# A change to a kernel

A Trainium2 kernel in raw Bass. Each change is traced through the code before it is run; then its result is given, and at the end why.

## The inputs

From the reference program:

~~~python
D_MODEL = 1024
BATCH = 1
SEQ = 512
DEPTH = 2
HEAD_DIM = 64
A_HEADS = 4
B_HEADS = 6
C_Q_HEADS = 6
C_KV_HEADS = 2
C_GROUP = C_Q_HEADS // C_KV_HEADS
A_W = A_HEADS * HEAD_DIM
B_W = B_HEADS * HEAD_DIM
C_W = C_Q_HEADS * HEAD_DIM
C_KV_W = C_KV_HEADS * HEAD_DIM
Q_BLOCK = 128
BAND_BLOCK = 128
SWA_WINDOW = 128
DILATED_PATTERNS = ((128, 1), (512, 4), (2048, 16))
ROPE_THETA = 10000.0
RMS_EPS = 1e-6
SPLIT_SIZES = (A_W, A_W, A_W, A_HEADS, A_W,
               B_W, B_W, B_W, B_W,
               C_W, C_KV_W, C_KV_W, C_W,
               D_MODEL, D_MODEL, D_MODEL)
IN_COLS = sum(SPLIT_SIZES)
N_MEM = 256
A_QK_DIM = 64
A_V_DIM = 2 * A_QK_DIM
A_QK_COLS = A_HEADS * 2 * A_QK_DIM
A_WIDTH = A_HEADS * A_V_DIM
POOL_WINDOWS = (2, 4, 8, 16)
POOL_GROUPS = len(POOL_WINDOWS)
POOL_GROUP_DIM = (D_MODEL // 2) // POOL_GROUPS
POOL_WIDTH = POOL_GROUPS * POOL_GROUP_DIM
EVEN_IN = 2 * A_QK_COLS + A_WIDTH + POOL_WIDTH
EVEN_MIX = A_WIDTH + POOL_WIDTH
X_HEADS = 4
def setup_inputs(seed=0):
    out = dict(first_inputs(seed))
    for name, value in second_inputs(seed + 1).items():
        if name != "x":
            out[name + "_2"] = value
    return out
def setup_inputs(seed=0):
    import zlib
    import numpy as np
    out = dict(_drawn_inputs(seed))
    spreads = {}
    factors = {'sinks': 8.0,
     'mem_norm_g_2': 8.0,
     'norm_xattn_g_2': 8.0,
     'final_norm_g_2': 7.882,
     'lambda_q1_2': 3.095,
     'lambda_k1_2': 8.0,
     'subln_g_2': 4.844,
     'norm_mlp_g_2': 2.921}
    for name, (base, spread) in spreads.items():
        noise = np.random.default_rng([zlib.crc32(name.encode()), seed]).standard_normal(out[name].shape)
        drawn = base * np.exp(spread * noise) if base else spread * noise
        out[name] = __import__('jax').numpy.asarray(drawn.astype(out[name].dtype))
    for name, factor in factors.items():
        out[name] = (out[name] * factor).astype(out[name].dtype)
    return out
~~~

## The kernel

This version passes the check below. Parts that the changes do not touch are left out, as marked.

~~~python
import numpy as np
import concourse.bass as bass
from concourse import mybir
F32 = mybir.dt.float32
F32R = mybir.dt.float32r
ACT = mybir.ActivationFunctionType
ALU = mybir.AluOpType
AX = mybir.AxisListType.X
NEG = -1.0e30
EPS = 1e-6
NRAW, NHI, NLO, NTMP, NTMX = 4, 4, 3, 5, 4
NCUT = 2
# ... lines 13 to 23 left out
def halves(a, n=8):
    return tuple((a + 128 * i, a + 128 * i + 64) for i in range(n))
def chunk(name, layer, rows, cols):
    return tuple((name, layer, r, c) for c in cols for r in rows)
def pair(name, layer, c0, c1=None, fa=False):
    c = [(c0, c0 + 64), (c0 + 128, c0 + 192) if c1 is None else (c1, c1 + 64)]
    blocks = [(name, q) for q in c] + ([("fa", (0, 0))] if fa else [])
    return [tuple((n, layer, r, q) for r in halves(512 * i, 4) for n, q in blocks) for i in range(2)]
# ... lines 32 to 85 left out
        if k is None or k in met:
# ... lines 87 to 103 left out
def schedule(T, A, plan, apart=()):
# ... lines 105 to 110 left out
    dry = plan is None
# ... lines 112 to 138 left out
    if not dry:
# ... lines 140 to 143 left out
    def fetch(j, *after):
        if dry or j >= len(plan):
# ... lines 146 to 149 left out
    def fetch_cut(j, k):
        if dry:
# ... lines 152 to 155 left out
    def split_cut(j, k):
        if dry:
# ... lines 158 to 164 left out
    def round_hi(j):
        if dry:
# ... lines 167 to 170 left out
    def rest_lo(j):
        if dry:
# ... lines 173 to 177 left out
    def ahead(i):
        if dry:
# ... lines 180 to 186 left out
    class Weight:
        def __init__(self, c):
            i = self.i = W["n"]
            W["n"] += 1
            used.append(c)
            if not dry:
                assert plan[i] == c
            ahead(i)
        def ready(self, n=0):
            if self.i < NCUT and n < 4:
                return [("lo", (self.i, 0))]
            return [("lo", self.i)]
        def hi(self, b, n=1):
            return (whi[:, 0, :] if dry else W["hi"][self.i])[:, 128 * b:128 * (b + n)]
        def lo(self, b, n=1):
            return (wlo[:, 0, :] if dry else W["lo"][self.i])[:, 128 * b:128 * (b + n)]
        def whole(self, low):
            return (wlo if low else whi)[:, 0, :] if dry else W["lo" if low else "hi"][self.i]
        def done(self, tile):
            if not dry:
                HI.give(W["hi"][self.i], tile)
                give_lo(W["lo"][self.i], tile)
            ahead(W["n"] - 1)
    def own(c):
        i = W["n"]
        W["n"] += 1
        used.append(c)
        mine.add(i)
        return i
# ... lines 216 to 264 left out
    def flush():
        batch = late[:]
        late.clear()
        for f in batch:
            f()
    def drain():
        while late:
            flush()
# ... lines 273 to 284 left out
    def finish(bank, p, evac):
        flush()
# ... lines 287 to 308 left out
    def gemm_tm(src, chunks, evac, nt=4):
        w = [Weight(c) for c in chunks]
# ... lines 311 to 341 left out
    def run(gen):
        for _ in gen:
            pass
    def square(src, after, n=512, scale=1.0):
# ... lines 346 to 348 left out
    def stats(sq, after, n=4, out=None, inv=1.0 / 1024, eps=EPS):
# ... lines 350 to 359 left out
    def diagonal(col, after, n=4):
# ... lines 361 to 451 left out
    def attention(units, done_pair):
# ... lines 453 to 470 left out
        def weigh(u):
            s, n = u["s"], u["id"]
            far, ffree = blocks.take()
            kh = u["cols"] // 128
# ... lines 475 to 513 left out
        for r in range(last + 2):
# ... lines 515 to 531 left out
            flush()
# ... lines 533 to 546 left out
            flush()
# ... lines 548 to 555 left out
            flush()
            if len(now) == 2:
                yield
                flush()
# ... lines 560 to 625 left out
    def branch(l, gcols, nk, slots, wname, rows, sink_):
        for m in range(0, 8, 2):
            box = []
            for d in range(2):
                w = Weight(chunk("w_in", l, halves(0), [(gcols + 128 * (m + d), gcols + 128 * (m + d) + 64)]))
                yield from gemm_fm(P0, w, parts8(), gate_evac(box))
            w = Weight(chunk(wname, l, rows, halves(128 * m, 2)))
# ... lines 633 to 646 left out
    def split_into(dst, m, src, after, give=None, read=None):
# ... lines 648 to 693 left out
    def WI(l, c, c2=None):
        return Weight(chunk("w_in", l, halves(0), [(c, c + 64 if c2 is None else c2)]))
    for l in range(2):
# ... lines 697 to 723 left out
        def values_A():
            w = [Weight(c) for c in pair("w_in", l, VA, fa=True)]
# ... lines 726 to 776 left out
        def gens_C(tok):
# ... lines 778 to 784 left out
            yield from branch(l, GA, 2, [0, 1], "w_br_a", halves(0, 2), into_M(True))
        def gens_D():
            for i in range(3):
                yield from gemm_fm(P0, WI(l, ZC + 64 * i, ZC + 64 * (i + 3)), parts8(), to_silu(i, ztok))
            yield from branch(l, GB, 3, [2, 3, 4], "w_br_b", halves(0, 3), into_M(False))
        def units(kind, tok, npair, q, k, v):
            out = []
            groups = ((0, 1), (2, 3)) if kind == "sink" else ((0, 1), (2,), (3,))
            for pr in range(npair):
                for group in groups:
# ... lines 795 to 801 left out
                    u = dict(kind=kind, parts=parts, cols=at, pair=pr, first=group[0] == 0,
# ... lines 803 to 820 left out
        run(gens_A())
        flush()
# ... lines 823 to 844 left out
        run(branch(l, GC, 3, [5, 0, 1], "w_br_c", crow, into_P1))
        flush()
# ... lines 847 to 863 left out
        for m in range(8):
            w = Weight(chunk("w_out", l, halves(0), halves(128 * m, 1)))
            run(gemm_fm(P1, w, parts8(), ev(m)))
# ... lines 867 to 957 left out
    def even_in():
        for i in range(2, 4):
            w = Weight(chunk("ab_w_in", 0, halves(0), halves(512 + 128 * i, 1)))
# ... lines 961 to 966 left out
    for i in range(2):
        w = Weight(chunk("ab_w_in", 0, halves(0), halves(512 + 128 * i, 1)))
        run(gemm_fm(P0, w, parts8(), to_rows(1.0, kE[:, i, :], tok, ("k", i))))
# ... lines 970 to 973 left out
    def queries(i):
        w = Weight(chunk("ab_w_in", 0, halves(0), halves(128 * i, 1)))
# ... lines 976 to 1005 left out
    def project(g):
        w = Weight(chunk("ab_w_in", 0, halves(0), halves(1536 + 128 * g, 1)))
# ... lines 1008 to 1020 left out
    run(prep)
    mcol, mrow, lamt = K["mcol"], K["mrow"], K["lam"]
    run(queries(0))
    waiting.pop(3)()
    def fill_E():
        yield from queries(1)
        yield from values_E(1)
        w = Weight(tuple(("pool_w", g, (0, 64), (0, 64)) for g in range(4)))
# ... lines 1029 to 1049 left out
    def split_kv(l, free):
# ... lines 1051 to 1059 left out
        for h in range(4):
# ... lines 1061 to 1064 left out
            cols = slice(512 * c, 512 * c + 512)
            part(vhi[l][2 * j + c], T["VMR"][:, j, cols], VM[:, j, cols], [("v", 4 * c + i) for i in range(4)])
# ... lines 1067 to 1069 left out
    def kv(l, before=None):
        kvt = kvtok[l]
        for h in range(4):
            while before and not all("T" in u for u in before[2 * h:2 * h + 2]):
                yield
            for i in (2 * h, 2 * h + 1):
                w = Weight(chunk("xattn_wkv", l, halves(0), halves(128 * i, 1)))
# ... lines 1077 to 1088 left out
    for h in range(4):
        for group in ((0, 1), (2,), (3,)):
            parts = [((0, 128, 0), (128, 256, 1))[i] if len(group) == 2 else (0, 128 * (i + 1), i) for i in group]
            eun.append(dict(
                kind="mix", parts=parts, cols=sum(n for _, n, _ in parts), pair=h, first=group[0] == 0,
# ... lines 1094 to 1145 left out
    def wo_E(m):
        w = Weight(chunk("ab_w_out", 0, halves(0), halves(128 * m, 1)))
# ... lines 1148 to 1151 left out
    for _ in range(4):
        next(early[2])
        flush()
    for k in range(3):
        assert P1.tok[k] is not None
        for g in early:
            next(g)
            flush()
    drain()
    assert all(P1.tok)
    for g in early:
        run(g)
    cuts = split_kv(0, [k for _, f in blocks.idle + grouped.idle for k in f])
    for m in range(3, 8):
        for _ in range(2):
            next(cuts, None)
        run(wo_E(m))
    run(cuts)
    row_end()
    def mixed(name, i, rows, scale, gname, src):
# ... lines 1172 to 1174 left out
        for m in range(8):
            w = Weight(chunk(name, i, rows, halves(128 * m, 1)))
# ... lines 1177 to 1180 left out
    def cross(l, gname):
# ... lines 1182 to 1186 left out
        def qs(h):
            for d in range(2):
                i = 2 * h + d
                w = Weight(chunk("xattn_wq", l, halves(0), halves(128 * i, 1)))
# ... lines 1191 to 1205 left out
        run(qs(0))
        flush()
# ... lines 1208 to 1271 left out
        def main():
            n = len(un)
            if l == 1:
                for i in range(n + 2):
# ... lines 1276 to 1280 left out
                    flush()
# ... lines 1282 to 1286 left out
                    flush()
                return
            for i in range(n + 2):
# ... lines 1290 to 1295 left out
                flush()
# ... lines 1297 to 1302 left out
                flush()
# ... lines 1304 to 1308 left out
        def wo(m):
            w = Weight(chunk("xattn_wo", l, halves(0), halves(128 * m, 1)))
# ... lines 1311 to 1313 left out
        steps = {2: ["gain 0"], 3: ["add 0"], 4: ["high 0", "gain 1"], 5: ["low 0", "add 1"], 6: ["high 1", "gain 2"],
                 7: ["low 1", "add 2"]}
# ... lines 1316 to 1335 left out
            drive(main(), fill(), 25, 6, lead=6)
        if open_:
            open_.append(wo(order[2]))
            for _ in range(6):
                next(open_[2])
        for n in range(8):
            run(open_[n] if n < len(open_) else wo(order[n]))
            combine(*steps.get(n, []))
        row_end()
    T4R, T4F = T["E3R"], T["E3"]
    ttok, tsum = [None] * 4, [None] * 4
    def combine(*work):
        for w in work:
            what, k = w.split()
            k = int(k)
            u = tsum[k]
            both, hi, lo = wide(T4F[:, 8 + 2 * k:10 + 2 * k, :]), T4R[:, 2 * k:2 * k + 2, :], T4R[:, 8 + 2 * k:10 + 2 * k, :]
            if what == "gain":
                u.t, free = TMP.take()
                u.id = emit("gain", t=u.t, free=free, after=u.x, x=X[:, k, :], col=gcol(u.gain, k)).id
            elif what == "add":
                emit("combine", t=u.t, of=u.id, x=X[:, k + 4, :], col=gcol(u.gain, k + 4), T=both,
                     read=("x_values", ids["x_values"]))
                TMP.give(u.t, ("combined", u.id))
            elif what == "high":
                u.h = emit("split_hi", dst=wide(hi), src=both, after=("combined", u.id), read=None).id
            else:
                emit("split_lo", of=u.h, dst=wide(lo), src=both, hi=wide(hi))
                ttok[k] = [("split_lo", u.h)]
    def moving(b):
        if b[0] == "B":
            r, n = int(b[1]) - 1, 256 * (int(b[2]) - 1)
            return lambda k: (P0.hi[:, 4 * r + k, n:n + 256], P0.lo[:, 4 * r + k, n:n + 256], P0.tok[4 * r + k])
        i = {"T1": 0, "T3": 1, "T2": 2, "T4": 3}[b]
        def block(k):
            r, n = 2 * k + i // 2, 256 * (i % 2)
            return T4R[:, r, n:n + 256], T4R[:, 8 + r, n:n + 256], ttok[k]
        return block
    prods = [0]
    def product(bank, w, b0, by, start, free):
        key = "product", prods[0]
        prods[0] += 1
        factor = moving(by)
        for k in range(4):
            mh, ml, ready = factor(k)
            emit("mm", out=bank[:, 0:256], sh=w.hi(b0 + k), sl=w.lo(b0 + k), mh=mh, ml=ml, first=start and k == 0,
                 end=k == 3, free=free if k == 0 else [], need=w.ready() + ready, tile=key if k == 3 else None,
                 again=True)
            tick()
        return key
    def mlp(l, nxt):
        def relu(t, src, ready, slot, free=(), read=None):
            s = emit("relu", t=t, src=src, ready=ready, row=N.row, free=list(free))
            split_into(P1, slot, t, ("relu_square", s.id), give=t, read=read)
            return "relu", s.id
        def first_tile(i, w):
            def evac(bank, p):
                t, free = TMP.take()
                return relu(t, bank, [p], i, free)
            return gemm_fm(P0, w, parts8(), evac)
        def second_tile(c, m, w, d):
            def evac(bank, p):
                o = "add_x", emit("add_x", x=X[:, m, :], bank=bank, p=p).id
                if c == 7:
                    nxt(m, o)
                return o
            return gemm_fm(P1, w, [(4 * d + k, 4 * (c % 2) + k) for k in range(4)], evac, last=d == 1)
        def second(c, m0=0):
            for m in range(m0, 8, 2):
                w = Weight(chunk("mlp_w2", l, halves(512 * c, 4), halves(128 * m, 2)))
                for d in range(2):
                    yield from second_tile(c, m + d, w, d)
        def by_halves():
            w = [Weight(chunk("mlp_w2", l, halves(512 * 7, 4), halves(128 * m, 2))) for m in range(0, 8, 2)]
            for half in range(2):
                for m in range(8):
                    def evac(bank, p, m=m):
                        o = "add_x", emit("add_x", x=X[:, m, 256 * half:256 * half + 256], bank=bank[:, 0:256], p=p).id
                        nxt(half, m, o)
                        return o
# ... lines 1416 to 1430 stand in the diff
        if l == 0:
            mfree = [k for i in range(8) for k in kvtok[1]["v", i]]
            pfree = [k for _, f in turned.idle for k in f]
        else:
            mfree = [k for ap, f in PTS.idle if ap is pairs[1] for k in f]
            pfree = [k for ap, f in PTS.idle if ap is pairs[0] for k in f]
        tfree = [k for _, f in TB.idle for k in f]
        MHs, MLs = Ring([]), Ring([])
        for i in range(2):
            MHs.give(T["MH"][:, 4 * i:4 * i + 4, :].rearrange("p a b -> p (a b)"), *mfree)
            MLs.give(T["ML"][:, 4 * i:4 * i + 4, :].rearrange("p a b -> p (a b)"), *mfree)
        S1H, S1L = Ring([]), Ring([])
        S1H.give(PTbR[:, 0, :], *pfree)
        S1L.give(PTbR[:, 1, :], *pfree)
        S1 = Tb[:, 2, :]
        W["borrowed"], W["back"] = wide(TbR[:, 0:2, :]), None
        if not dry:
            LO.give(W["borrowed"], *tfree)
        banks = SB.idle[1:], OB.idle, PTP.idle
        SB.idle, OB.idle, PTP.idle = SB.idle[:1], [], []
        PB = Ring([])
        for g in banks:
            PB.idle += g
        assert len(PB.idle) == 4
        U = [Rec() for _ in range(15)]
        def landed(i):
            return f"raw{i % NRAW}", i
        def u0(n):
            if not dry:
                i = raws[n][0]
                U[n]["u0"] = Parts(raw_of(i), [landed(i)], HI, LO, give_lo)
        def sums(n):
            if not dry:
                i, j = raws[n][:2]
                s = emit("sums", t=S1, a11=raw_of(i, 0, 512), a12=raw_of(i, 512, 512), a21=raw_of(j, 0, 512),
                         a22=raw_of(j, 512, 512), need=[landed(j), U[n]["u0"].key] + (tfree if n == 0 else []))
                U[n]["sums"] = s.id
        def u1(n):
            if not dry:
                U[n]["u1"] = Parts(raw_of(raws[n][0]), [("sums", U[n]["sums"])], HI, LO, give_lo)
        def u2(n):
            if not dry:
                U[n]["u2"] = Parts(raw_of(raws[n][1]), [("sums", U[n]["sums"])], HI, LO, give_lo)
        def u3(n):
# ... lines 1475 to 1481 stand in the diff
            if not dry and n < 14 and name in U[n]:
                key = U[n][name].rest()
# ... lines 1484 to 1498 stand in the diff
        low(0, "u2", 1)
        u3(0)
        def pair_of_tiles(n):
            u, c = U[n], 1 + n // 2
            slot = 4 * (c % 2) + 2 * (n % 2)
# ... lines 1504 to 1513 stand in the diff
                if l == 0:
                    W["back"] = []
                    LO.idle, gone = ([x for x in LO.idle if x[0] is not W["borrowed"]],
                                     [x for x in LO.idle if x[0] is W["borrowed"]])
                    W["back"] += [k for _, f in gone for k in f]
            (bx, xf), (bz, zf), (bv, vf) = PB.take(), PB.take(), PB.take()
            x, z, v = bx[:, 0:256], bz[:, 0:256], bv[:, 0:256]
            (tA, af), (tB, bf) = TMP.take(), TMP.take()
            a0, a1, b0, b1 = tA[:, 0:256], tA[:, 256:512], tB[:, 0:256], tB[:, 256:512]
            def snap(dst, p, free=()):
                return "snapped", emit("snap", dst=dst, src=x, after=p, free=list(free)).id
            def add(dst, bank, *after):
                return "c_add", emit("c_add", dst=dst, bank=bank, after=list(after)).id
            p = product(bx, u["u0"], 0, "B11", True, xf)
            s1 = snap(a0, p, af)
# ... lines 1529 to 1544 stand in the diff
                ahead(W["n"] - 1)
            p = product(bx, u["u1"], 0, "T2", False, [s1])
            s2 = snap(b0, p, bf)
            if more:
                low(n + 1, "u0")
            p7 = product(bv, u["u2"], 0, "T3", True, vf)
            if more:
                sums(n + 1)
            other(1)
            if more:
                u1(n + 1)
                w2(n + 1, 0)
            else:
                ahead(W["n"] - 1)
            p = product(bx, u["u3"], 0, "T1", False, [s2])
            u["u3"].done(p)
            U[14]["S1"] = p
            s3 = snap(b1, p)
            c22 = add(b1, v, s3, p7)
            low(n + 1, "u1", 0)
            other(2)
            low(n + 1, "w0", 2)
            if more:
                u3(n + 1)
            p = product(bx, u["u1"], 4, "B22", False, [s3])
            u["u1"].done(p)
            c12 = snap(a1, p)
            PB.give(bx, c12)
            low(n + 1, "u3")
            if not more:
                ahead(W["n"] - 1)
            p = product(bv, u["u2"], 4, "T4", False, [c22])
            u["u2"].done(p)
            c21 = add(b0, v, s2, p)
            PB.give(bv, c21)
            if more:
# ... lines 1581 to 1595 stand in the diff
        if dry:
            for k in range(8):
                P1.tok[k] = []
        for g, ring in zip(banks, (SB, OB, PTP)):
            names = [ap for ap, _ in g]
            ring.idle += [x for x in PB.idle if any(x[0] is ap for ap in names)]
        if l == 0:
            S1free = [U[14]["S1"]] if not dry else []
            TB.idle = [(Tb[:, i, :], W["back"] if not dry else []) for i in range(2)] + [(S1, S1free)]
            turned.idle = [(turned.idle[0][0], S1free)]
            K["M"] = [k for _, f in MHs.idle + MLs.idle for k in f]
        flush()
        run(second(6, 4))
        if l == 0:
            run(second(7))
        else:
            by_halves()
    cross(0, "mlp0")
    def n1(m, o):
        norm_tile(m, o, "mix1", P0, sqa)
    mlp(0, n1)
    row_end()
    R2 = E3[:, 8, :]
    emit("conv_zero", dst=UP[:, 0:2, 0:16])
    squared = [False]
    for m in range(8):
        box = {}
        def ev_c(bank, p):
            if not squared[0]:
                emit("row_squared", dst=R2, row=N.row)
                squared[0] = True
            t, free = TMP.take()
            box["t"], box["id"] = t, emit("conv_c", t=t, bank=bank, p=p, r2=R2, free=free).id
            return "conv_c", box["id"]
        def ev_x(bank, p, m=m):
            zb = UP[:, m % 2, :]
            emit("conv_x", t=box["t"], bank=bank, p=p, z=zb[:, 16:528],
                 taps=[(zb[:, 16 - k:528 - k], gcol(f"cw{2 - k}", m)) for k in range(3)])
            return "conv_x", box["id"]
        def ev_b(bank, p, m=m):
            s, free = TMP.take()
            emit("conv_b", s=s, t=box["t"], bank=bank, p=p, free=free, row=N.row)
            TMP.give(box["t"], ("conv_out", m))
            split_into(P1, m, s, ("conv_out", m), give=s)
            return "conv_b", m
        for base, ev in ((1024, ev_c), (2048, ev_x), (0, ev_b)):
            w = Weight(chunk("conv_w_in", 0, halves(0), halves(base + 128 * m, 1)))
            run(gemm_fm(P0, w, parts8(), ev))
    flush()
    cuts = split_kv(1, [k for _, f in blocks.idle + grouped.idle + turned.idle for k in f])
    for n, _ in enumerate(mixed("conv_w_out", 0, halves(0), 1.0, "xa1", P1)):
        if n % 8 == 3:
            next(cuts)
    run(cuts)
    row_end()
    pairs = [[T["PTbR"][:, i, :] for i in range(2)],
             [T["MH"][:, 2 * i:2 * i + 2, :].rearrange("p a b -> p (a b)") for i in range(2)]]
    PTS.idle = [(pairs[0], turned.idle[0][1]), (pairs[1], K["M"])]
    SB.idle, PTP.idle = SB.idle[1:], SB.idle[:1]
    assert len(SB.idle) == 2
    cross(1, "mlp1")
    end = [{"sum": [SQ[:, 256 * h:256 * h + 256], None], "gained": []} for h in range(2)]
    def final_norm(half):
        h = end[half]
        bank, free = SB.take()
        t7, sq7 = h["t7"]
        a = 4 * half
        s = emit("final_sums", half=half, bank=bank, free=free, sums=h["sum"][0], after=h["sum"][1], t7=t7, sq7=sq7,
                 out=NS[:, a:a + 2])
        TMP.give(t7, ("final_sums", half))
        SB.give(bank, ("final_ms", half))
        h["diag"] = diagonal(RC[:, a:a + 2], rstd(NS[:, a:a + 2], ("final_ms", half), RC[:, a:a + 2]), n=2)
    def final_row(half):
        h = end[half]
        d, ready = h["diag"]
        bank, free = SB.take()
        emit("final_row", half=half, bank=bank[:, 0:256], free=free, d=d[:, 0:256], after=ready)
        h["row"] = bank
        TMP.give(d, ("final_row", half))
    def send(half, m, n):
# ... lines 1676 to 2069 left out
def vector_program(e, steps, at, mark, T):
# ... lines 2071 to 2073 left out
    for s in steps:
# ... lines 2075 to 2094 left out
        elif s.name == "combine":
# ... lines 2096 to 2568 left out
NAMES = {"w_in": "w_in", "w_br_a": "w_br_a", "w_br_b": "w_br_b", "w_br_c": "w_br_c", "w_out": "w_out",
         "ab_w_in": "ab_w_in_2", "ab_w_out": "ab_w_out_2", "conv_w_in": "conv_w_in_2",
         "conv_w_out": "conv_w_out_2", "xattn_wq": "xattn_wq_2", "xattn_wkv": "xattn_wkv_2",
         "xattn_wo": "xattn_wo_2", "mlp_w1": "mlp_w1_2", "mlp_w2": "mlp_w2_2"}
# ... lines 2573 to 2634 left out
    I = {k: _np.asarray(v) for k, v in inputs.items()}
# ... lines 2636 to 2688 left out
~~~

## The check

Each version is built for the chip and then run in the instruction-level simulator with its race detector on. The run must end, and the outputs must be finite and agree with the reference within bounds. A version can fail by a data race, a semaphore race, a deadlock, NaN or inf, wrong values, a read of memory that it has not written, or a refusal by the build. The simulator fills memory that was never written with NaN and refuses most reads of bytes that still belong to an earlier tile.

## Change 1, to the kernel above

~~~diff
--- before.py
+++ after.py
@@ -1416,15 +1416,15 @@
                     d = m % 2
                     run(gemm_fm(P1, w[m // 2], [(4 * d + k, 4 + k) for k in range(4)], evac, N=256,
                                 last=half == 1 and d == 1, n0=256 * half))
-        def w1(i):
-            return chunk("mlp_w1", l, halves(0), halves(128 * i, 1))
-        w0 = [Weight(w1(i)) for i in range(2)]
+        w0 = [Weight(chunk("mlp_w1", l, halves(0), halves(128 * i, 1))) for i in range(4)]
         raws = {}
         for n in range(14):
-            c, m = (n - 1) // 2, 4 * ((n - 1) % 2)
-            raws[n] = [own(w1(4 + 2 * n + i)) for i in range(2)]
-            raws[n] += [own(w1(2 + i) if n == 0 else
-                            chunk("mlp_w2", l, halves(512 * c, 4), halves(128 * m + 256 * i, 2))) for i in range(2)]
+            cols, c, m = 512 + 256 * n, (n - 1) // 2, 4 * ((n - 1) % 2)
+            raws[n] = [own(chunk("mlp_w1", l, halves(0), halves(cols + 128 * i, 1))) for i in range(2)]
+            if n < 2:
+                raws[n] += [own(chunk("mlp_w2", l, halves(0, 4), halves(256 * n, 2)))]
+            else:
+                raws[n] += [own(chunk("mlp_w2", l, halves(512 * c, 4), halves(128 * m + 256 * i, 2))) for i in range(2)]
         if dry:
             ttok[:] = [[]] * 4
         Tb, PTb, TbR, PTbR = T["Tb"], T["PTb"], T["TbR"], T["PTbR"]
@@ -1475,7 +1475,7 @@
             if not dry:
                 U[n]["u3"] = Parts(S1, [("sums", U[n]["sums"])], S1H, S1L, width=512)
         def w2(n, k):
-            if not dry:
+            if not dry and 2 + k < len(raws[n]):
                 i = raws[n][2 + k]
                 U[n][f"w{k}"] = Parts(raw_of(i), [landed(i)], MHs, MLs)
         def low(n, name, of=None):
@@ -1484,15 +1484,17 @@
                 if of is not None:
                     fetch(raws[n][of] + NRAW, key)
         combine("high 2", "gain 3")
-        u0(0)
         run(first_tile(0, w0[0]))
         combine("low 2", "add 3")
+        run(first_tile(1, w0[1]))
+        combine("high 3")
+        u0(0)
+        run(first_tile(2, w0[2]))
+        combine("low 3")
         low(0, "u0")
         sums(0)
-        combine("high 3")
         u1(0)
-        run(first_tile(1, w0[1]))
-        combine("low 3")
+        run(first_tile(3, w0[3]))
         low(0, "u1", 0)
         u2(0)
         w2(0, 0)
@@ -1504,10 +1506,10 @@
             more = n + 1 < 14
             c2, m2 = (n - 1) // 2, 4 * ((n - 1) % 2)
             def other(i):
-                if n:
+                if n >= 2:
                     run(second_tile(c2, m2 + i, u[f"w{i // 2}"], i % 2))
-                elif i % 2 == 0:
-                    run(first_tile(2 + i // 2, u[f"w{i // 2}"]))
+                elif i % 2:
+                    run(second_tile(0, 2 * n + i // 2, u["w0"], i // 2))
                 return "mm", tiles[0] - 1
             if not more:
                 W["h"] = W["l"] = W["n"]
@@ -1529,16 +1531,15 @@
             if n == 0:
                 low(n, "u3")
                 low(n, "w0", 2)
-                w2(n, 1)
             else:
                 low(n, "w1", 3)
             p = product(bz, u["u0"], 4, "B21", True, zf)
             u["u0"].done(p)
             c11 = add(a0, z, s1, p)
             PB.give(bz, c11)
+            if n == 0:
+                flush()
             other(0)
-            if n == 0:
-                low(n, "w1", 3)
             if more:
                 u0(n + 1)
             else:
@@ -1581,15 +1582,13 @@
                 u2(n + 1)
             else:
                 ahead(W["n"] - 1)
-            if n == 0:
-                flush()
             end = other(3)
             relu(tA, tA, [c11, c12], slot, read=end)
             relu(tB, tB, [c22, c21], slot + 1, read=end)
             low(n + 1, "u2", 1)
             if more:
                 w2(n + 1, 1)
-        for n in range(14):
+        for n in range(0, 14):
             if dry:
                 continue
             pair_of_tiles(n)
~~~

### Trace

1. Hunks in order.
- (a) `w0` becomes four `Weight`s (mlp_w1 tiles 0 to 3). `raws[0]` and `raws[1]` now own three chunks each, the third being mlp_w2 columns `halves(256 * n, 2)`. This touches plan indices, raw slots and the HI/LO rings.
- (b) `w2` gets a length guard.
- (c) The prologue runs four first tiles, with `u0(0)`, `sums(0)` and the combine steps moved among them. This touches P1 slots 0 to 3, TMP and T4.
- (d) `other` runs two second tiles for n of 0 and 1.
- (e) `w2(n, 1)` and `low(n, "w1", 3)` go away for n=0, and a `flush()` comes before `other(0)`.
- (f) The old `flush()` before `other(3)` is removed. `range(0, 14)` is the same range.

2. Chunks and coverage. Let s be the first plan index of the MLP. The old count was 2 + 14·4 = 58; the new one is 4 + 3 + 3 + 12·4 = 58. The w1 columns `512 + 256 * n + 128 * i` equal the old `128 * (4 + 2n + i)`, so tiles 4 to 31 are still owned, and tiles 0 to 3 are Weights. For w2, n=0 gives columns 0..255 and n=1 gives 256..511. n=2 has c=0, m=4 and gives 512.. and 768... The old n=1 loaded the first two of these. No chunk is missing or doubled.

3. Does each second tile use the right weight half and X row? For n<2 the call is `second_tile(0, 2 * n + i // 2, u["w0"], i // 2)`. At n=0, i=1 gives m=0, d=0 and i=3 gives m=1, d=1. At n=1 it gives m=2 and m=3. The weight begins at column 256n, so row block 2n+d matches `4 * d + k`. At n=2, c2=0 and m2=4, so m=4..7. Chunk 0 therefore adds all eight X rows once. n=3 has c2=1, m2=0, and n=13 has c2=6, m2=0, followed by the unchanged `second(6, 4)`.

4. P1 lifetime. Chunk 0 reads slots 0..3, written by first tiles 0..3. `slot = 4 * (c % 2) + 2 * (n % 2)` gives 4 at n=0, 6 at n=1, 0 at n=2 and 2 at n=3. Could the slot 0 and 1 writes at n=2 overtake readers? The last chunk 0 reader is `other(3)` of n=2, and both relus carry `read=end`. At n=3, slots 2 and 3 are also written after `other(3)`, by which time chunk 0 has no reader left. Slots 4..7 are first read at n=3, after n=0 and n=1 wrote them. At n=4 slots 4 and 5 are overwritten after that pair's own chunk 1 reads. The order holds.

5. Is tile 3's evacuation recorded before tile 3 is read? `finish` begins with `flush()`, so the deferred part of the evacuation of `first_tile(3, w0[3])` stays in `late`. The products do not visibly flush. The new `if n == 0: flush()` stands before `other(0)`, and the first reader is `other(1)`. The old code likewise had one flush between tile 3 in `other(2)` and the first second tile at n=1, so the nesting depth of `late` needed is unchanged. The removed flush therefore has no remaining client. The evacuation of `other(1)` is an add_x and defers nothing.

6. TMP at that flush: tA, tB, tile 3's t and perhaps tile 2's t make four of NTMP = 5. Gain 3's tile was returned at "add 3". At n=1 `other(0)` no longer flushes, so n=0's tA and tB may still be out beside n=1's: four again. The second tiles' evacuation is an add_x that takes no TMP. The ring does not run dry.

7. Raw slots and fetches. raws[0] = s+4, 5, 6; raws[1] = s+7, 8, 9; raws[2] = s+10..13. The Weights s..s+3 are not owned, and their conversions should lead to fetches s+4..s+7 as before, though `ahead` is left out. Then `low(0,"u1",0)` fetches s+8, `low(0,"u2",1)` s+9 and `low(0,"w0",2)` s+10. Next `low(1,"u1",0)` fetches s+11, `low(1,"w0",2)` s+13 and `low(1,"u2",1)` s+12. n=2 fetches s+14..17. Every index appears once, each after its slot's last reader. s+13 before s+12 is the old +6 before +5 order, in different slots. `low(1, "w1", 3)` closes on `name in U[n]`, because the guarded `w2(1, 1)` made no entry.

8. Is `sums(0)` still after the last read of raw s+4 by u0? The order is `u0(0)`, tile 2, `low(0, "u0")`, `sums(0)`, `u1(0)`. It also needs `U[n]["u0"].key` and both landings. s+5 follows s+1, whose weight is used up by then.

9. Ring capacity. At `u0(0)` HI holds s+2, s+3 and then u0: three of four. At `u1(0)`, after tile 2, it holds s+3, u0, u1. At `u2(0)` it holds u0, u1, u2. LO has three slots plus the borrowed one. If s+3's low half goes into the borrowed Tb region, it carries `*tfree`, and `give_lo` returns it when tile 3 is done. No dependency leads from s+3 back to u0.

10. MHs/MLs have two slots. w0(0) now lives until `other(3)` of n=0, where `last=d == 1` releases it. `w2(1, 0)` comes earlier, after `other(1)`, and takes the second slot; `low(1, "w0", 2)` takes the second MLs slot. `w2(1, 1)` does nothing. At n=1, `w2(2, 0)` finds w0(0)'s slot free, w0(1) frees in `other(3)`, then `w2(2, 1)` takes it. Peak is two. Both low halves are recorded before first use: w0(0) at the head of n=0, w0(1) after `other(2)` of n=0.

11. X is now modified one pair earlier. Could add_x overwrite X while combine still reads it? The second tile at n=0 follows `product(bx, u["u1"], 0, "T2", ...)` and the T3 product. Those need `ttok[k]` for all k, and hence gain, add, high and low 3. The Trainium skill's TensorE page says matmuls start and complete in program order, so the second tile's completion, which add_x takes as `p`, implies those reads ended. `low 3` is recorded before tile 3, so no token is absent.

12. PSUM: the new second tile runs while groups in bx and bv are open. The PSUM page warns that a second group's first matmul in the same bank clears the first group's bits. The old first tiles ran amid these products too, through the same `gemm_fm`, and PB is a separate ring of four banks. The bank choice inside `gemm_fm` is left out; nothing printed ties it to PB. The deferred part of tile 3's evacuation waits through the early products, and those need no P1 data, so no cycle forms.

13. Dry pass: `pair_of_tiles` is skipped, and Weight and own record the same order in both passes. The two extra first tiles take ordinary dry views. P1 tokens are overwritten with `[]` before `second(6, 4)`.

14. Weighing: coverage, slots, rings, fetch chain and deferred work all close. The riskiest new access is the n=0 second tile reading P1 slot 3, closed by the `flush()` before `other(0)`. Next is the early add_x, closed by the T2 product's need on `ttok`. What remains is the unseen `ahead` with four Weights before owned chunks. The forecast is a pass.

Verdict before the run: it passes the check (chance of passing: 88 in 100).

### Result

The version passed the check. It also gave the right result on a Trainium2 chip.

## Why change 1 passed

A near version failed with a data race:

~~~text
RaceCondition: Single-core race (core 0)
WRITE(t_P1L_56) without proper synchronization with prior op READ(t_P1L_56) which is PE instruction #6289, but this WRITE is only synchronized with PE instructions through #6254.
Prior Instruction I-18216 :  PE Matmult out=[dt.float32@ps_set+512:[[4096, 128], [1, 512]]] in=[dt.float32r@t_P1L_56_set+1536:[[4096, 128], [1, 512]], dt.float32r@t_MH_95_set+384:[[2048, 128], [1, 128]]] start_tensor_calc=False stop_tensor_calc=False tile_size=(128, 128) tile_position=(0, 0) 
[cut]
~~~

From that version to this one:

~~~diff
--- before.py
+++ after.py
@@ -1538,4 +1538,6 @@
             c11 = add(a0, z, s1, p)
             PB.give(bz, c11)
+            if n == 0:
+                flush()
             other(0)
             if more:
~~~

The easiest place to break is the first mlp_w2 tile, which now runs at n=0. It reads P1 slots 0 to 3, and slot 3 comes from `first_tile(3, w0[3])`, run just before the loop. The deferred part of its `split_into(P1, ...)`, which writes P1L, stays in `late` until a flush. `finish` starts with `flush()`, but the next `finish` is that of the second tile itself, after its matmuls have been emitted. `other(0)` does nothing at n=0. Hence the explicit `if n == 0: flush()` is what records the slot 3 write before `other(1)` emits its reader.

The near version lacks exactly those two lines. Its message names a matmul reading `t_P1L` at offset 1536, which is 3 × 512, slot 3. The other operand is `t_MH` at 384, which is 3 × 128: block k=3 with d=0, the `other(1)` tile. The write of P1L was recorded after that read and is synchronized with PE only through #6254, while the reader is #6289.

The rule comes from the code: a reader must be emitted after the flush that records its producer. The message confirms it. The previous kernel had its `flush()` after `other(2)` of n=0, before the first second tile at n=1. The changed version also gave the right result on a chip.

The trace in hindsight. The forecast was right. Step 5 decided it: the deferred part of tile 3's evacuation stays in `late`, and the new flush precedes `other(1)`; step 14 names the same access, slot 3. One false detail: step 8 says `sums(0)` "also needs" "both landings". Of the two landings its need list holds `landed(j)` alone, beside the u0 key; raw i's landing is reached through u0. The ordering conclusion stands. The recounts of 58 chunks, the P1 slots, fetch indices and two MH slots hold. Steps 7 and 9 rest on the left-out `ahead`, step 6 on left-out TMP takes, and step 12 on the left-out bank choice in `gemm_fm`. The pass settles those doubts for the simulated run, and the right chip result agrees for that one run.

To carry over. When a consumer tile is moved to directly follow its producers in a builder with deferred evacuations, check that a flush records the last producer's write before the consumer's matmuls are emitted; the flush in the consumer's own `finish` is too late.
